# Retiming of the later RWKV chunk steps (inverse levels, state chain and output tail) in the interleaved lane schedule

A Trainium2 kernel in raw Bass, reviewed for correctness before it was run.

## The reference

~~~python
import jax, jax.numpy as jnp
from jax import lax
import numpy as np
D_MODEL = 2048
BATCH = 1
SEQ = 512
DEPTH = 2
N_MIXERS = 2
BLOCK = 128
NEG_INF = -1e30
RMS_EPS = 1e-6
FOX_HEAD_DIM = 64
FOX_HEADS = D_MODEL // FOX_HEAD_DIM
FOX_WIDTH = FOX_HEADS * FOX_HEAD_DIM
FOX_IN = 4 * FOX_WIDTH + FOX_HEADS
SWA_HEAD_DIM = 64
SWA_Q_HEADS = D_MODEL // SWA_HEAD_DIM
SWA_KV_HEADS = SWA_Q_HEADS // 8
SWA_GROUP = SWA_Q_HEADS // SWA_KV_HEADS
SWA_WINDOW = 128
SWA_WIDTH = SWA_Q_HEADS * SWA_HEAD_DIM
SWA_KV_WIDTH = SWA_KV_HEADS * SWA_HEAD_DIM
SWA_IN = 2 * SWA_WIDTH + 2 * SWA_KV_WIDTH
ROPE_THETA = 500000.0
ROT_DIM = SWA_HEAD_DIM // 4
N_FOX_LAYERS = (DEPTH + 1) // 2
N_SWA_LAYERS = DEPTH // 2
def rmsnorm(x, g):
    x32 = x.astype(jnp.float32)
    y = x32 * lax.rsqrt(jnp.mean(x32 * x32, axis=-1, keepdims=True) + RMS_EPS)
    return (y * g.astype(jnp.float32)).astype(x.dtype)
def partial_rope(x, pos):
    half = ROT_DIM // 2
    inv_freq = ROPE_THETA ** (-jnp.arange(half, dtype=jnp.float32) / half)
    ang = pos[:, None] * inv_freq[None, :]
    cos = jnp.cos(ang)[None, :, None, :]
    sin = jnp.sin(ang)[None, :, None, :]
    x32 = x.astype(jnp.float32)
    x1, x2 = x32[..., :half], x32[..., half:ROT_DIM]
    rot = jnp.concatenate([x1 * cos - x2 * sin, x2 * cos + x1 * sin], axis=-1)
    return jnp.concatenate([rot.astype(x.dtype), x[..., ROT_DIM:]], axis=-1)
def fox_attention(q, k, v, log_f):
    B, S, H, d = q.shape
    nb = S // BLOCK
    scale = d ** -0.5
    c = jnp.cumsum(log_f, axis=1).transpose(0, 2, 1)
    kf = k.astype(jnp.float32)
    key_pos = jnp.arange(S)
    qb = q.reshape(B, nb, BLOCK, H, d).transpose(1, 0, 2, 3, 4)
    cb = c.reshape(B, H, nb, BLOCK).transpose(2, 0, 1, 3)
    def one_block(args):
        qi, ci, i = args
        s = jnp.einsum('bqhd,bkhd->bhqk', qi.astype(jnp.float32), kf) * scale
        s = s + ci[..., None] - c[:, :, None, :]
        qpos = i * BLOCK + jnp.arange(BLOCK)
        mask = key_pos[None, :] <= qpos[:, None]
        s = jnp.where(mask[None, None], s, NEG_INF)
        p = jax.nn.softmax(s, axis=-1).astype(v.dtype)
        return jnp.einsum('bhqk,bkhd->bqhd', p, v)
    out = lax.map(one_block, (qb, cb, jnp.arange(nb)))
    return out.transpose(1, 0, 2, 3, 4).reshape(B, S, H * d)
def swa_attention(q, k, v, sinks):
    B, S = q.shape[:2]
    nb = S // BLOCK
    scale = SWA_HEAD_DIM ** -0.5
    qb = q.reshape(B, nb, BLOCK, SWA_KV_HEADS, SWA_GROUP, SWA_HEAD_DIM)
    def band(t):
        tp = jnp.pad(t, ((0, 0), (BLOCK, 0), (0, 0), (0, 0)))
        tp = tp.reshape(B, nb + 1, BLOCK, SWA_KV_HEADS, SWA_HEAD_DIM)
        return jnp.concatenate([tp[:, :-1], tp[:, 1:]], axis=2)
    kw, vw = band(k), band(v)
    s = jnp.einsum('bnqhgd,bnkhd->bnhgqk', qb.astype(jnp.float32), kw.astype(jnp.float32)) * scale
    t_loc = jnp.arange(BLOCK)[:, None]
    j_loc = jnp.arange(2 * BLOCK)[None, :]
    diff = t_loc + BLOCK - j_loc
    key_abs = (jnp.arange(nb)[:, None, None] - 1) * BLOCK + j_loc[None]
    mask = (diff >= 0)[None] & (diff < SWA_WINDOW)[None] & (key_abs >= 0)
    s = jnp.where(mask[None, :, None, None], s, NEG_INF)
    sink = sinks.astype(jnp.float32).reshape(SWA_KV_HEADS, SWA_GROUP)[None, None, :, :, None, None]
    m = jnp.maximum(jnp.max(s, axis=-1, keepdims=True), sink)
    e = jnp.exp(s - m)
    denom = jnp.sum(e, axis=-1, keepdims=True) + jnp.exp(sink - m)
    p = (e / denom).astype(v.dtype)
    o = jnp.einsum('bnhgqk,bnkhd->bnqhgd', p, vw)
    return o.reshape(B, S, SWA_WIDTH)
def first_inputs(seed: int = 0) -> dict:
    key = jax.random.key(seed)
    ks = jax.random.split(key, 10)
    x = jax.random.normal(ks[0], (BATCH, SEQ, D_MODEL), jnp.float32)
    norm_g = 1.0 + 0.02 * jax.random.normal(ks[1], (DEPTH, D_MODEL), jnp.float32)
    fox_w_in = jax.random.normal(ks[2], (N_FOX_LAYERS, D_MODEL, FOX_IN), jnp.float32) * D_MODEL ** -0.5
    fox_b_f = (jnp.linspace(1.0, 6.0, FOX_HEADS, dtype=jnp.float32)[None, :]
               + 0.1 * jax.random.normal(ks[3], (N_FOX_LAYERS, FOX_HEADS), jnp.float32))
    fox_w_out = jax.random.normal(ks[4], (N_FOX_LAYERS, FOX_WIDTH, D_MODEL), jnp.float32) * FOX_WIDTH ** -0.5
    swa_w_in = jax.random.normal(ks[5], (N_SWA_LAYERS, D_MODEL, SWA_IN), jnp.float32) * D_MODEL ** -0.5
    swa_sinks = 0.5 * jax.random.normal(ks[6], (N_SWA_LAYERS, SWA_Q_HEADS), jnp.float32)
    swa_w_out = jax.random.normal(ks[7], (N_SWA_LAYERS, SWA_WIDTH, D_MODEL), jnp.float32) * SWA_WIDTH ** -0.5
    final_g = 1.0 + 0.02 * jax.random.normal(ks[8], (D_MODEL,), jnp.float32)
    return {"x": x, "norm_g": norm_g, "fox_w_in": fox_w_in, "fox_b_f": fox_b_f,
            "fox_w_out": fox_w_out, "swa_w_in": swa_w_in, "swa_sinks": swa_sinks,
            "swa_w_out": swa_w_out, "final_g": final_g}
def first_block(x, norm_g, fox_w_in, fox_b_f, fox_w_out, swa_w_in, swa_sinks, swa_w_out, final_g):
    B, S, _ = x.shape
    pos = jnp.arange(S, dtype=jnp.float32)
    for i in range(DEPTH):
        h = rmsnorm(x, norm_g[i])
        j = i // N_MIXERS
        if i % N_MIXERS == 0:
            p = h @ fox_w_in[j]
            W = FOX_WIDTH
            q = p[..., :W].reshape(B, S, FOX_HEADS, FOX_HEAD_DIM)
            k = p[..., W:2 * W].reshape(B, S, FOX_HEADS, FOX_HEAD_DIM)
            v = p[..., 2 * W:3 * W].reshape(B, S, FOX_HEADS, FOX_HEAD_DIM)
            gate = p[..., 3 * W:4 * W]
            log_f = jax.nn.log_sigmoid(p[..., 4 * W:].astype(jnp.float32) + fox_b_f[j].astype(jnp.float32))
            y = fox_attention(q, k, v, log_f)
            w_out = fox_w_out[j]
        else:
            p = h @ swa_w_in[j]
            WQ, WK = SWA_WIDTH, SWA_KV_WIDTH
            q = p[..., :WQ].reshape(B, S, SWA_Q_HEADS, SWA_HEAD_DIM)
            k = p[..., WQ:WQ + WK].reshape(B, S, SWA_KV_HEADS, SWA_HEAD_DIM)
            v = p[..., WQ + WK:WQ + 2 * WK].reshape(B, S, SWA_KV_HEADS, SWA_HEAD_DIM)
            gate = p[..., WQ + 2 * WK:]
            q = partial_rope(q, pos)
            k = partial_rope(k, pos)
            y = swa_attention(q, k, v, swa_sinks[j])
            w_out = swa_w_out[j]
        y = y * jax.nn.silu(gate)
        x = x + y @ w_out
    return rmsnorm(x, final_g)
DEPTH_2 = 1
CHUNK = 64
D_RWKV = D_MODEL // 2
D_HGRN = D_MODEL - D_RWKV
RWKV_HEAD = 64
RWKV_HEADS = D_RWKV // RWKV_HEAD
DECAY_RANK = max(32, int(round(1.8 * D_RWKV ** 0.5 / 32)) * 32)
A_RANK = max(32, int(round(1.8 * D_RWKV ** 0.5 / 32)) * 32)
VRES_RANK = max(32, int(round(1.3 * D_RWKV ** 0.5 / 32)) * 32)
HGRN_EXPAND = 128
HGRN_HEADS = D_HGRN // HGRN_EXPAND
HGRN_HEAD_V = D_HGRN // HGRN_HEADS
RWKV_COLS = 4 * D_RWKV + DECAY_RANK + A_RANK
HGRN_COLS = 4 * D_HGRN
IN_COLS = RWKV_COLS + HGRN_COLS
ALPHA = (2 * DEPTH_2) ** 0.25
BETA = (8 * DEPTH_2) ** -0.25
LN_EPS = 1e-5
GN_EPS = 64e-5
RMS_EPS_2 = 1e-5
LB_FLOOR = 1e-30
def _heads(t, n):
    return t.reshape(t.shape[:-1] + (-1, n))
def _layer_norm(x, w, b):
    x = x.astype(jnp.float32)
    mu = jnp.mean(x, -1, keepdims=True)
    var = jnp.mean(jnp.square(x - mu), -1, keepdims=True)
    return (x - mu) * lax.rsqrt(var + LN_EPS) * w + b
def _token_shift(y, mu):
    y_prev = jnp.pad(y, ((0, 0), (1, 0), (0, 0)))[:, :-1]
    return y + mu * (y_prev - y)
def _rwkv7_scan(r, w, k, v, a_vec, b_vec):
    Bsz, T, H, N = r.shape
    def step(S, inp):
        r_t, w_t, k_t, v_t, a_t, b_t = inp
        sa = jnp.einsum('bhij,bhj->bhi', S, a_t)
        S = S * w_t[:, :, None, :] + sa[..., None] * b_t[:, :, None, :] + v_t[..., None] * k_t[:, :, None, :]
        return S, jnp.einsum('bhij,bhj->bhi', S, r_t)
    S0 = jnp.zeros((Bsz, H, N, N), jnp.float32)
    xs = tuple(jnp.moveaxis(t, 1, 0) for t in (r, w, k, v, a_vec, b_vec))
    _, o = lax.scan(step, S0, xs)
    return jnp.moveaxis(o, 0, 1)
def _rwkv7_branch(rw, v_first, w0, w_up, a0, a_up, k_k, k_a, r_k, gn_w, gn_b, v_mix):
    r, k, v, z, wd, ad = jnp.split(
        rw, [D_RWKV, 2 * D_RWKV, 3 * D_RWKV, 4 * D_RWKV, 4 * D_RWKV + DECAY_RANK], axis=-1)
    w_raw = w0 + jnp.tanh(wd) @ w_up
    decay = jnp.exp(-jnp.exp(-jax.nn.softplus(-w_raw) - 0.5))
    a = jax.nn.sigmoid(a0 + ad @ a_up)
    if v_mix is None:
        v_first = v
    else:
        v0, v_down, v_up = v_mix
        v = v + (v_first - v) * jax.nn.sigmoid(v0 + (v @ v_down) @ v_up)
    kk = _heads(k * k_k, RWKV_HEAD)
    kk = kk / jnp.maximum(jnp.sqrt(jnp.sum(kk * kk, -1, keepdims=True)), 1e-12)
    k = k * (1.0 + (a - 1.0) * k_a)
    rh, kh, vh = _heads(r, RWKV_HEAD), _heads(k, RWKV_HEAD), _heads(v, RWKV_HEAD)
    ah = _heads(a, RWKV_HEAD)
    o = _rwkv7_scan(rh, _heads(decay, RWKV_HEAD), kh, vh, -kk, kk * ah)
    mu = jnp.mean(o, -1, keepdims=True)
    var = jnp.mean(jnp.square(o - mu), -1, keepdims=True)
    o = (o - mu) * lax.rsqrt(var + GN_EPS) * _heads(gn_w, RWKV_HEAD) + _heads(gn_b, RWKV_HEAD)
    o = o + jnp.sum(rh * kh * _heads(r_k, RWKV_HEAD), -1, keepdims=True) * vh
    return o.reshape(rw.shape[:-1] + (D_RWKV,)) * jax.nn.silu(z), v_first
def _hgrn2_chunkwise(q, log_f, k, i):
    Bsz, T, H, DK = q.shape
    DV = i.shape[-1]
    NC = T // CHUNK
    def to_chunks(t):
        return jnp.moveaxis(t.reshape(Bsz, NC, CHUNK, H, t.shape[-1]), 1, 0)
    causal = jnp.tril(jnp.ones((CHUNK, CHUNK), bool))[None, :, :, None, None]
    def step(S, inp):
        q_c, lf_c, k_c, i_c = inp
        b = jnp.cumsum(lf_c, axis=1)
        diff = b[:, :, None] - b[:, None, :]
        decay = jnp.where(causal, jnp.exp(jnp.where(causal, diff, 0.0)), 0.0)
        att = jnp.einsum('btshd,bshd->btsh', q_c[:, :, None] * decay, k_c)
        o_intra = jnp.einsum('btsh,bshv->bthv', att, i_c)
        o_inter = jnp.einsum('bthd,bhdv->bthv', q_c * jnp.exp(b), S)
        b_last = b[:, -1]
        k_dec = k_c * jnp.exp(b_last[:, None] - b)
        S = S * jnp.exp(b_last)[..., None] + jnp.einsum('bshd,bshv->bhdv', k_dec, i_c)
        return S, o_intra + o_inter
    S0 = jnp.zeros((Bsz, H, DK, DV), jnp.float32)
    _, o = lax.scan(step, S0, (to_chunks(q), to_chunks(log_f), to_chunks(k), to_chunks(i)))
    return jnp.moveaxis(o, 0, 1).reshape(Bsz, T, H, DV)
def _hgrn2_branch(hg, lb, g_norm_w):
    q, f_raw, i_in, z = jnp.split(hg, 4, axis=-1)
    q = jax.nn.silu(q)
    log_lb = jnp.log(jnp.maximum(lb, LB_FLOOR))
    log_f = jnp.logaddexp(log_lb, jnp.log1p(-lb) + jax.nn.log_sigmoid(f_raw))
    k = (1.0 - lb) * jax.nn.sigmoid(-f_raw)
    o = _hgrn2_chunkwise(_heads(q, HGRN_EXPAND), _heads(log_f, HGRN_EXPAND),
                         _heads(k, HGRN_EXPAND), _heads(i_in, HGRN_HEAD_V))
    o = o * lax.rsqrt(jnp.mean(o * o, -1, keepdims=True) + RMS_EPS_2)
    return o.reshape(hg.shape[:-1] + (D_HGRN,)) * g_norm_w * jax.nn.silu(z)
def second_inputs(seed: int = 0) -> dict:
    key = jax.random.key(seed)
    ks = jax.random.split(key, 24)
    L, L1 = DEPTH_2, DEPTH_2 - 1
    def nrm(k, shape, s):
        return s * jax.random.normal(k, shape, jnp.float32)
    x = nrm(ks[0], (BATCH, SEQ, D_MODEL), 1.0)
    col_scale = jnp.concatenate([
        jnp.ones((2 * D_RWKV,), jnp.float32), jnp.full((D_RWKV,), BETA, jnp.float32),
        jnp.ones((D_RWKV + DECAY_RANK + A_RANK,), jnp.float32),
        jnp.ones((2 * D_HGRN,), jnp.float32), jnp.full((D_HGRN,), BETA, jnp.float32),
        jnp.ones((D_HGRN,), jnp.float32)])
    w_in = nrm(ks[1], (L, D_MODEL, IN_COLS), D_MODEL ** -0.5) * col_scale
    shift_mu = jax.random.uniform(ks[2], (L, RWKV_COLS), jnp.float32)
    ramp = (jnp.arange(D_RWKV, dtype=jnp.float32) / (D_RWKV - 1)) ** 0.85
    w_decay0 = -6.0 + 5.0 * ramp + nrm(ks[3], (L, D_RWKV), 0.1)
    w_decay_up = nrm(ks[4], (L, DECAY_RANK, D_RWKV), 0.3 * DECAY_RANK ** -0.5)
    a0 = nrm(ks[5], (L, D_RWKV), 0.1)
    a_up = nrm(ks[6], (L, A_RANK, D_RWKV), 0.3 * A_RANK ** -0.5)
    k_k = 0.85 + nrm(ks[7], (L, D_RWKV), 0.05)
    k_a = 1.0 + nrm(ks[8], (L, D_RWKV), 0.05)
    r_k = nrm(ks[9], (L, D_RWKV), 0.1)
    ln_x_w = 1.0 + nrm(ks[10], (L, D_RWKV), 0.05)
    ln_x_b = nrm(ks[11], (L, D_RWKV), 0.02)
    v_mix0 = 1.0 + nrm(ks[12], (L1, D_RWKV), 0.1)
    v_mix_down = nrm(ks[13], (L1, D_RWKV, VRES_RANK), D_RWKV ** -0.5)
    v_mix_up = nrm(ks[14], (L1, VRES_RANK, D_RWKV), 0.3 * VRES_RANK ** -0.5)
    lb_logits = nrm(ks[15], (L, D_HGRN), 0.5)
    g_norm_w = 1.0 + nrm(ks[16], (L, D_HGRN), 0.05)
    w_out = nrm(ks[17], (L, D_MODEL, D_MODEL), BETA * D_MODEL ** -0.5)
    ln_w = 1.0 + nrm(ks[18], (L, D_MODEL), 0.05)
    ln_b = nrm(ks[19], (L, D_MODEL), 0.02)
    return {"x": x, "w_in": w_in, "shift_mu": shift_mu, "w_decay0": w_decay0,
            "w_decay_up": w_decay_up, "a0": a0, "a_up": a_up, "k_k": k_k, "k_a": k_a,
            "r_k": r_k, "ln_x_w": ln_x_w, "ln_x_b": ln_x_b, "v_mix0": v_mix0,
            "v_mix_down": v_mix_down, "v_mix_up": v_mix_up, "lb_logits": lb_logits,
            "g_norm_w": g_norm_w, "w_out": w_out, "ln_w": ln_w, "ln_b": ln_b}
def second_block(x, w_in, shift_mu, w_decay0, w_decay_up, a0, a_up, k_k, k_a, r_k, ln_x_w, ln_x_b,
              v_mix0, v_mix_down, v_mix_up, lb_logits, g_norm_w, w_out, ln_w, ln_b):
    out_dtype = x.dtype
    lb_sm = jax.nn.softmax(lb_logits.astype(jnp.float32), axis=0)
    lower_bounds = jnp.cumsum(lb_sm, axis=0) - lb_sm[0]
    h = x.astype(jnp.float32)
    v_first = None
    for l in range(DEPTH_2):
        proj = jnp.einsum('btd,dc->btc', h, w_in[l].astype(jnp.float32))
        rw = _token_shift(proj[..., :RWKV_COLS], shift_mu[l])
        hg = proj[..., RWKV_COLS:]
        v_mix = None if l == 0 else (v_mix0[l - 1], v_mix_down[l - 1], v_mix_up[l - 1])
        o_rwkv, v_first = _rwkv7_branch(rw, v_first, w_decay0[l], w_decay_up[l], a0[l], a_up[l],
                                        k_k[l], k_a[l], r_k[l], ln_x_w[l], ln_x_b[l], v_mix)
        o_hgrn = _hgrn2_branch(hg, lower_bounds[l], g_norm_w[l])
        y = jnp.einsum('btc,cd->btd', jnp.concatenate([o_rwkv, o_hgrn], axis=-1), w_out[l])
        h = _layer_norm(ALPHA * h + y, ln_w[l], ln_b[l])
    return h.astype(out_dtype)
def setup_inputs(seed=0):
    out = dict(first_inputs(seed))
    for name, value in second_inputs(seed + 1).items():
        if name != "x":
            out[name + "_2"] = value
    return out
def reference(
    x, norm_g, fox_w_in, fox_b_f, fox_w_out, swa_w_in, swa_sinks, swa_w_out, final_g, w_in_2,
    shift_mu_2, w_decay0_2, w_decay_up_2, a0_2, a_up_2, k_k_2, k_a_2, r_k_2, ln_x_w_2, ln_x_b_2,
    v_mix0_2, v_mix_down_2, v_mix_up_2, lb_logits_2, g_norm_w_2, w_out_2, ln_w_2, ln_b_2,
):
    x = first_block(
        x, norm_g, fox_w_in, fox_b_f, fox_w_out, swa_w_in, swa_sinks, swa_w_out, final_g,
    )
    return second_block(
        x, w_in_2, shift_mu_2, w_decay0_2, w_decay_up_2, a0_2, a_up_2, k_k_2, k_a_2, r_k_2,
        ln_x_w_2, ln_x_b_2, v_mix0_2, v_mix_down_2, v_mix_up_2, lb_logits_2, g_norm_w_2,
        w_out_2, ln_w_2, ln_b_2,
    )
_drawn_inputs = setup_inputs
def setup_inputs(seed=0):
    import zlib
    import numpy as np
    out = dict(_drawn_inputs(seed))
    spreads = {}
    factors = {'norm_g': 6.604,
     'swa_sinks': 34.329,
     'final_g': 2.683,
     'w_decay_up_2': 8.0,
     'a0_2': 7.577,
     'a_up_2': 2.82,
     'k_k_2': 45.332,
     'k_a_2': 6.186,
     'ln_x_w_2': 20.57,
     'ln_x_b_2': 47.664,
     'g_norm_w_2': 15.595,
     'ln_b_2': 2.809}
    for name, (base, spread) in spreads.items():
        noise = np.random.default_rng([zlib.crc32(name.encode()), seed]).standard_normal(out[name].shape)
        drawn = base * np.exp(spread * noise) if base else spread * noise
        out[name] = __import__('jax').numpy.asarray(drawn.astype(out[name].dtype))
    for name, factor in factors.items():
        out[name] = (out[name] * factor).astype(out[name].dtype)
    return out
~~~

## The kernel before

This version failed with a data race:

~~~text
RaceCondition: Single-core race (core 0)
WRITE(mc) without proper synchronization with prior op READ(mc) which is PE instruction #8961, but this WRITE is only synchronized with PE instructions through #8951.
Prior Instruction I-11812 :  PE Matmult wait:S[chunk_out_act]>=17 out=[dt.float32@bank5_set:[[512, 128], [1, 128]]] in=[dt.float32@mc_set+21617:[[22080, 128], [1, 128]], dt.float32@mc_set+11761:[[22080, 128], [1, 128]]] start_tensor_calc=True stop_tensor_calc=False tile_size=(128, 128) tile_position=(0, 0) 
Current Instruction I-24871 : DVE TensorTensor wait:S[dve_step]>=458 out=[dt.float32@mc_set+10993:[[22080, 128], [256, 4], [1, 128]]] in=[dt.float32@mb_set+12800:[[16384, 128], [1, 512]], dt.float32@mb_set+9216:[[16384, 128], [1, 512]]] op=AluOpType.mult  update:S[a_and_r]++1
~~~

Parts that the change does not touch are left out, as marked.

~~~python
from contextlib import ExitStack
import numpy as np
import concourse.bass as bass
from concourse import mybir
F32 = mybir.dt.float32
F32R = mybir.dt.float32r
BF16 = mybir.dt.bfloat16
U8 = mybir.dt.uint8
ALU = mybir.AluOpType
ACT = mybir.ActivationFunctionType
AX_X = mybir.AxisListType.X
P = 128
D = 2048
SEQ = 512
TT = SEQ // P
KT = D // P
N = 512
HD = 64
GROUPS = D // N
GH = N // HD
HEADS = D // HD
PAIRS = HEADS // 2
RW = 1024
CH = 128
NCH = SEQ // CH
LEVELS = 7
SUB = 32
SUBS = CH // SUB
FIRST_LEVEL = 5
ROWS = 2 * NCH * SUBS * SUB // P
MAT_STRIDE = SUBS * (SUB * CH + SUB)
RANK = 64
ROT = 8
ALPHA = 2.0 ** 0.25
NEG = -1e30
RMS_EPS = 1e-6
LN_EPS = 1e-5
GN_EPS = 64e-5
HGRN_EPS = 1e-5
LB_FLOOR = 1e-30
LB_SCALE = 2.0 ** 90
EXP_HALF = float(np.exp(-0.5))
BLOCK_SLOTS = KT // 2
FOX0, OUT0 = 0, PAIRS
KV = OUT0 + GROUPS
# ... lines 46 to 48 left out
WA = RW0 + 1
UNITS = 8
OUT2 = RW0 + 2 * UNITS + 1
BLOCKS = OUT2 + GROUPS
SLOT0 = [8 * b if b <= WA else 8 * b - 6 for b in range(BLOCKS)]
TOTAL_SLOTS = SLOT0[-1] + 2 * BLOCK_SLOTS
Y_ORDER = [*range(UNITS - 1), *range(UNITS, 2 * UNITS - 1), UNITS - 1, 2 * UNITS - 1]
NR, NH, LEAD = 5, 3, 2
UNITS0 = 8 * PAIRS
WORDS = 54848
# ... lines 59 to 62 left out
def build(nc, a, out):
    with ExitStack() as ctx:
        def sb(name, shape, dt=F32):
            return ctx.enter_context(nc.sbuf_tensor(name, shape, dt))
        def sem(name):
            return ctx.enter_context(nc.semaphore(name))
        def twin(name, words):
            with nc.sbuf_tensor(name, [P, words], F32) as plain:
# ... lines 71 to 75 left out
        banks = [ctx.enter_context(nc.psum_tensor(f"bank{b}", [P, N], F32)) for b in range(8)]
# ... lines 77 to 102 left out
        CONSTS = 6 * 16
# ... lines 104 to 112 left out
        def programs():
# ... lines 114 to 116 left out
            HI_AT, AREA_AT = NR * 1024, (NR + NH) * 1024
# ... lines 118 to 197 left out
            S_BANK, T_BANK, O_BANK = (banks[4], banks[5]), banks[6], banks[7]
            NORMAL = (1, 2, 4, 6, 8, 10, 12, 14, 16, 18)
            FIRST = (7, 8, 9, 10, 11, 12, 13, 14, 16, 18)
            LAST = (1, 2, 3, 4, 5, 6, 7, 8, 9, 10)
# ... lines 202 to 792 left out
                            if b == SWA0 and s == 0:
                                dve.wait_ge(rope_in, 32)
                                for t in range(TT):
                                    dve.wait_ge(bank_free[t], KV + 1)
                                rope(dve, st, kvtok[:, :, 0:4 * HD].rearrange("p t (h d) -> p t h d", h=GROUPS), GROUPS
                                     ).then_inc(krope, 1)
                                dve.wait_ge(krope, 1)
                            if (b - SWA0) % 2 == 1 and b < OUT1:
                                if s == 1:
                                    swa_turned_dve(dve, g)
                                for k in swa_steps(g, s):
                                    swa_step_dve(dve, st, g, k)
                            elif g >= 1:
                                if s == 0:
                                    for p in range(4):
                                        dve.wait_ge(wsig, 4 * (g - 1) + p + 1)
                                        dve.tensor_tensor(sgate[:, p, :], sgate[:, p, :], sgs[:, p % 2, :], ALU.mult
                                                          ).then_inc(wgate, 1)
                                for k in swa_steps(g - 1, 8 + s):
                                    swa_step_dve(dve, st, g - 1, k)
                                for p in swa_y_steps(g - 1, 8 + s):
                                    swa_y_dve(dve, g - 1, p)
                        if s == BLOCK_SLOTS - 1:
                            if b < OUT0:
                                fox_take(dve, st, b)
                            elif OUT0 <= b < KV or b >= OUT1:
                                n = b - (OUT0 if b < KV else OUT1)
                                dve.wait_ge(res_in[n % 2], 16 * (n // 2 + 1 + 2 * (b >= OUT1)))
                                for t in range(TT):
                                    dve.wait_ge(gemm_done, 4 * b + t + 1)
                                    to = xb[n % 2][:, t, :]
                                    dve.tensor_tensor(to, banks[t][:], to, ALU.add).then_inc(bank_free[t], 1)
                            elif b >= SWA0 and (b - SWA0) % 2 == 0:
                                for t in (1, 3):
                                    dve.wait_ge(gemm_done, 4 * b + t + 1)
                                    dve.tensor_scalar(qtok[:, t, :], banks[t][:], rstd8[:, t:t + 1], None, ALU.mult
                                                      ).then_inc(bank_free[t], 1)
                                for t in (0, 2):
                                    dve.wait_ge(bank_free[t], b + 1)
                                for t in (1, 3):
                                    dve.wait_ge(bank_free[t], b + 1)
                                rope(dve, st, qtok.rearrange("p t (h d) -> p t h d", h=GH), GH).then_inc(q_rot, 1)
                                if g:
                                    dve.wait_ge(k_turned, g)
                                dve.tensor_copy(kdup.rearrange("p t (h d) -> p t h d", h=2),
                                                kvtok[:, :, g * HD:(g + 1) * HD].unsqueeze(2).broadcast_to([P, TT, 2, HD])
                                                ).then_inc(kd_ready, 1)
                            elif b >= SWA0:
                                dve.wait_ge(rb_ready, 2)
                                for p in range(4):
                                    dve.wait_ge(gemm_done, 4 * b + p + 1)
                                    dve.tensor_tensor(sgate[:, p, :], banks[p][:], rb, ALU.mult).then_inc(bank_free[p], 1)
            def first_sp(sp):
                for i in range(KT // 2):
                    if i < 3:
                        sp.dma_start(w_raw[:, i, :, :], a["w1"][i].rearrange("p (k n) -> p k n", k=2)).then_inc(w_full[i], 16)
                    sp.dma_start(x_chan[:, 2 * i:2 * i + 2, :], a["xt"][:, 2 * i:2 * i + 2, :]).then_inc(x_in[i], 16)
                for to, frm in ((ident[:], "ident"), (identb[:], "identb"), (maskb[:], "maskb"), (small[:, 12:16], "eps"),
                                (tril4[:], "tril4"), (lmaskt[:], "lmaskt")):
                    sp.dma_start(to, a[frm]).then_inc(consts_in, 16)
                for s in range(3, SLOT0[RW0]):
                    if s >= NR:
                        sp.wait_ge(w_free, s - NR + 2)
                    sp.dma_start(w_raw[:, s % NR, :, :], a["w1"][s].rearrange("p (k n) -> p k n", k=2)
                                 ).then_inc(w_full[s % NR], 16)
            def first_pool(pool):
                pool.dma_start(gains_t[:], a["gains_t"]).then_inc(gains_in, 16)
                pool.wait_ge(x_in[2], 16)
                pool.dma_start(w_f, a["w_f"]).then_inc(par_in, 16)
                pool.dma_start(b_f[0:HEADS, :], a["b_f"]).then_inc(par_in, 16)
                pool.dma_start(sinkb, a["sinks"].broadcast_to([P, HEADS])).then_inc(par_in, 16)
                pool.dma_start(cos_, a["cos"]).then_inc(rope_in, 16)
                pool.dma_start(sin_, a["sin"]).then_inc(rope_in, 16)
                x_rows, x1_rows, x2_rows = [a[k].rearrange("(t p) n -> p t n", p=P) for k in ("x", "x1", "x2")]
                pool.wait_ge(fc_ready, 2)
                for c in range(PAIRS):
                    if c:
                        pool.wait_ge(s_done, 8 * c)
                    for e in range(2):
                        for i in range(2):
                            row, frm = (1 - e) * HD + i, HEADS * i + 2 * c + e
                            pool.dma_start(k_sums[row:row + 1, e, :], f_c[frm:frm + 1, :]).then_inc(fc_in, 16)
                    for raw, to, taken in ((q_raw32, q_both, bank_free[0]), (k_raw32, k_twice, bank_free[1])):
                        pool.wait_ge(taken, FOX0 + c + 1)
                        for e in range(2):
                            hs = slice(e * HD, (e + 1) * HD)
                            at = slice((1 - e) * HD, (2 - e) * HD) if to is k_twice else hs
                            pool.tensor_copy(to[at, e, :], raw[hs, :]).then_inc(qk_copied, 1)
                pool.wait_ge(s_done, 8 * PAIRS)
                pool.dma_start(xb[0], x_rows[:, :, 0:N]).then_inc(res_in[0], 16)
                pool.wait_ge(pv_done, HEADS)
                pool.dma_start(xb[1], x_rows[:, :, N:2 * N]).then_inc(res_in[1], 16)
                for n in range(GROUPS):
                    for t in range(TT):
                        pool.wait_ge(bank_free[t], OUT0 + n + 1)
                    pool.dma_start(x1_rows[:, :, n * N:(n + 1) * N], xb[n % 2]).then_inc(x1_stored, 16)
                    if n < 2:
                        pool.wait_ge(x1_stored, 16 * (n + 1))
                        pool.wait_ge(x1_sq, 4 * n + 4)
                        pool.wait_ge(x1_turned, 4 * n + 4)
                        pool.dma_start(xb[n], x_rows[:, :, (n + 2) * N:(n + 3) * N]).then_inc(res_in[n], 16)
                pool.wait_ge(x1_stored, 16 * GROUPS)
                pool.wait_ge(y_lo_ready, 2 * KT)
                for n in range(2):
                    pool.dma_start(xb[n], x1_rows[:, :, n * N:(n + 1) * N]).then_inc(res_in[n], 16)
                second_params(pool)
                for n in range(GROUPS):
                    for t in range(TT):
                        pool.wait_ge(bank_free[t], OUT1 + n + 1)
                    pool.dma_start(x2_rows[:, :, n * N:(n + 1) * N], xb[n % 2]).then_inc(x1_stored, 16)
                    if n < 2:
                        pool.wait_ge(x1_stored, 16 * (GROUPS + n + 1))
                        pool.wait_ge(x1_sq, KT + 4 * n + 4)
                        pool.wait_ge(x1_turned, KT + 4 * n + 4)
                        pool.dma_start(xb[n], x1_rows[:, :, (n + 2) * N:(n + 3) * N]).then_inc(res_in[n], 16)
                pool.wait_ge(x1_stored, 16 * 2 * GROUPS)
            KIND = [("rw", 0), ("wa", 0), ("rw", 1)]
            for i in range(UNITS - 2):
                KIND += [("hg", i), ("rw", i + 2)]
            KIND += [("hg", i) for i in (UNITS - 2, UNITS - 1)] + [("out", n) for n in range(GROUPS)]
            assert RW0 + len(KIND) == BLOCKS and KIND[OUT2 - RW0] == ("out", 0)
            BLOCK_OF = {kind: RW0 + i for i, kind in enumerate(KIND)}
            hc = Carve(mb[:])
            hqs, hf, hi_, hz, hk, hb, hl, he, hkd, hkdtm, hitm = [hc(SEQ) for _ in range(11)]
            mix, att = [hc(SEQ) for _ in range(2)], hc(NCH, CH)
            hs_, o_tm = hc(P), hc(TT, P)
            hss, hroot, hrstd, hgl = [hc(NCH) for _ in range(4)]
            osum, ovar, oroot, orstd = [hc(TT * 2) for _ in range(4)]
            gexp, lbc = hc(2, NCH), hc(UNITS, 8)
            assert hc.at <= 8192
            ho, hqe = hi_, hf
            x3 = mb[:, 0:8192].rearrange("p (t n) -> p t n", t=TT)
            hc.at = 8192
            t_at = hc.at
            cs_, cc, ep, em, ea, asg, kk, sqk, sg = [hc(SEQ) for _ in range(9)]
            c3 = sg
            rsh, ksh = hc(SEQ), hc(SEQ)
            vs, zs, ft = hc(2, SEQ), hc(2, SEQ), hc(SEQ)
            raw = mb[:, t_at:t_at + 4 * (SEQ + 1)].rearrange("p (j s) -> p j s", j=4)
            scr = mb[:, t_at + 4 * (SEQ + 1):t_at + 8 * SEQ + 4].rearrange("p (j s) -> p j s", j=4)
            xr = [mb[:, t_at + TT * N * i:t_at + TT * N * (i + 1)].rearrange("p (t n) -> p t n", t=TT) for i in range(2)]
            gb = [mb[:, t_at + 2 * TT * N + N * i:t_at + 2 * TT * N + N * (i + 1)] for i in range(2)]
            zs_split = mb_split[:, t_at + 13 * SEQ:t_at + 15 * SEQ].rearrange("p (j s) -> p j s", j=2)
            vs_split = mb_split[:, t_at + 11 * SEQ:t_at + 13 * SEQ].rearrange("p (j s) -> p j s", j=2)
            hz_split, hkdtm_split = mb_split[:, 3 * SEQ:4 * SEQ], mb_split[:, 9 * SEQ:10 * SEQ]
            rc_ = Carve(area, SEQ)
            up, wa, reset = rc_(RW), rc_(SEQ), rc_(SEQ)
            par, mu, wa_mu, hpar, omka = rc_(UNITS, 7), rc_(UNITS, 4), rc_(1), rc_(UNITS, 2), rc_(UNITS)
            par_end = rc_.at
            ar, bt, kt_ = rc_(NCH, 2, P), rc_(SEQ), rc_(SEQ)
            vtm, btm, ktm = rc_(TT, P), rc_(TT, P), rc_(TT, P)
            ln_at = rc_.at
            m8, xt, xw = rc_(2 * NCH, 4 * P), rc_(2 * NCH, P), rc_(2 * NCH, P)
            y0, yb, yt = [rc_(ROWS, SUB) for _ in range(3)]
            ub = xw.rearrange("p q n -> p (q n)").rearrange("p (j i) -> p j i", i=SUB)
            r0s, us, stbd, stmp = rc_(P), rc_(P), rc_(P), rc_(P)
            stats, mv, lroot, lrstd, lshift = rc_(TT, 4, 6), rc_(TT, 2), rc_(TT), rc_(TT), rc_(TT)
            ln_w, ln_b = area[:, ln_at:ln_at + D], area[:, ln_at + D:ln_at + 2 * D]
            bones = bmask = small[:, 16:16 + P]
            W0, A0, K_K, K_A, R_K, GNW, GNB = range(7)
            LB, OML, LLB, L1M = 4, 5, 6, 7
            rstdA = rstd8
            rp_in, lb_ex, lb_dv = sem("rw_params_in"), sem("lb_act"), sem("lb_dve")
            sh_ready, z_sig, kk_ready, kk_sq = sem("shifted"), sem("z_sigmoid"), sem("kk_ready"), sem("kk_squared")
            cc_ready, kk_norm, exps_ready = sem("decay_sums"), sem("kk_normed"), sem("decay_exps")
            rkr_ready, ar_ready, bk_ready, copies_ready = sem("rkr_ready"), sem("a_and_r"), sem("b_and_k"), sem("b_and_k_copied")
            wa_ready = sem("wa_ready")
            d_done, d_free = sem("d_bank_done"), sem("d_bank_free")
            c_pe, c_act, c_dve = sem("chunk_products"), sem("chunk_out_act"), sem("chunk_out_dve")
            m8_zeroed, inv_zeroed = sem("m8_zeroed"), sem("inv_zeroed")
            a_out, ub_in, inv_step, yb_out, xt_in = (sem("a_stored"), sem("sub_blocks_in"), sem("inv_step"), sem("inv_stored"),
                                                     sem("xt_in"))
            held, eye_in = sem("held"), sem("eye_in")
            o_var, o_root, o_ready = sem("o_var"), sem("o_root"), sem("o_ready")
            y_rw, y_rw_hi, y_rw_lo, y_rw_st = sem("rw_y"), sem("rw_y_high"), sem("rw_y_low"), sem("rw_y_stored")
            h_in, h_sig, h_qs, h_lf, h_ln = sem("h_in"), sem("h_sigmoid"), sem("h_q_ready"), sem("h_log_in"), sem("h_log_out")
            h_b, h_exp, h_dif, h_lexp, h_mix = sem("h_sums"), sem("h_exps"), sem("h_level_in"), sem("h_level_exp"), sem("h_mix")
            h_kd, h_s, h_o, h_root, h_ready = sem("h_kd"), sem("h_state"), sem("h_o_out"), sem("h_root"), sem("h_ready")
            y_h, y_h_hi, y_h_lo, y_h_st = sem("h_y"), sem("h_y_high"), sem("h_y_low"), sem("h_y_stored")
            y_in = [sem(f"y_in{i}") for i in range(KT // 2 - 1)]
            x2_in = [sem("x2_in0"), sem("x2_in1")]
            x2_ready, ln_in, ln_var, ln_root, ln_mid = sem("x2_ready"), sem("ln_in"), sem("ln_var"), sem("ln_root"), sem("ln_mid")
            ln_scaled, ln_times, ln_ready, ln_out = sem("ln_scaled"), sem("ln_times"), sem("ln_ready"), sem("out_stored")
            ln_added = sem("ln_added")
            LANE0 = RW0 + 2
            STATE = 4 + 3 * (LEVELS - FIRST_LEVEL)
            CHUNK_K = STATE + 3 * NCH - 1
            PART_B, CHUNKS = 8, 12
            END = CHUNKS + CHUNK_K
            def rw_at(u, k):
                i = k - CHUNKS
                late = 0 if u else 5
                if k < PART_B:
                    return (128 * u - 54 if u else 7) + 2 * k
                if k < CHUNKS:
                    return 120 * u + 16 + late + 2 * (k - PART_B)
                begin = 120 * u + 26 + late
                if i < 4:
                    return begin + 2 * i
                if i < STATE:
                    return begin + 65 + 5 * (i - 4) // 2
                if i < CHUNK_K:
                    return begin + 80 + 5 * (i - STATE) // 2
                return begin + 108 + 3 * (i - CHUNK_K)
            def hg_at(h, m):
                rate = {UNITS - 2: 23, UNITS - 1: 20}.get(h, 45)
                return 64 * (BLOCK_OF["hg", h] + 1 - LANE0) + 1 + m * rate // 10
            RW_K, HG_M = END + 6, 27
            AT = {}
            for u in range(UNITS):
                for k in range(RW_K):
                    AT.setdefault(rw_at(u, k), ([], []))[0].append((u, k))
                for m in range(HG_M):
                    AT.setdefault(hg_at(u, m), ([], []))[1].append((u, m))
            def lane_steps(b, points=range(8 * BLOCK_SLOTS)):
                for point in points:
                    rw, hg = AT.get(64 * (b - LANE0) + point, ((), ())) if b >= LANE0 else ((), ())
                    yield from (("rw", u, k) for u, k in rw)
                    yield from (("hg", u, k) for u, k in hg)
            D_BANK = banks[7]
            D_USES = {("rw", k): 1 for k in (0, 1, 2, END + 3)}
            D_USES |= {("hg", m): 1 for m in (0, *range(8, 16), 17, 24)} | {("hg", m): 1 + (m < 21) for m in range(18, 22)}
            D_BEFORE, D_INDEX = {}, {}
            for b in range(LANE0, BLOCKS):
                for lane, u, k in lane_steps(b):
                    if (lane, k) in D_USES:
                        D_INDEX[lane, u, k] = len(D_INDEX)
                        D_BEFORE[lane, u, k] = sum(D_USES[x, z] for x, _, z in D_BEFORE)
            assert len(D_INDEX) == UNITS * len(D_USES)
            def d_claim(pe, *key):
                if D_BEFORE[key]:
                    pe.wait_ge(d_free, D_BEFORE[key])
            def d_wait(eng, *key):
                eng.wait_ge(d_done, D_INDEX[key] + 1)
            def d_out(eng, *key):
                eng.wait_ge(d_free, D_BEFORE[key] + D_USES[key[0], key[2]])
            CHUNK = [("V", 6, "act"), ("N", 6, "dve"), ("B", 6, "act"), ("K", 6, "act")]
            CHUNK += [(f"G{q}", 4 + q % 2, "dve") for q in range(2 * NCH)]
            for lv in range(FIRST_LEVEL, LEVELS):
                for what, eng in (("X", "act"), ("W", "act"), ("T", "dve")):
                    CHUNK += [(f"{what}{lv}{p}", 4 + p, eng) for p in range(2)]
                    if (what, lv) == ("W", LEVELS - 1):
                        CHUNK += [("R0", 6, "act")]
            for c in range(NCH):
                CHUNK += [(f"R{c}", 6, "act")] * (c > 0) + [(f"U{c}", 4, "dve"), (f"O{c}", 5, "act")]
                CHUNK += [(f"S{c}", 6, "dve")] * (c < NCH - 1)
            C_BANK = {name: banks[b] for name, b, _ in CHUNK if b}
            C_SEM = {"pe": c_pe, "act": c_act, "dve": c_dve}
            def c_count(who, name):
                names = [x for x, bank, eng in CHUNK if (bank if who == "pe" else eng == who)]
                return len(names), names.index(name) + 1
            def c_wait(eng, who, n, name):
                rate, upto = c_count(who, name)
                if n >= 0:
                    eng.wait_ge(C_SEM[who], rate * n + upto)
            def halves(x, lv):
                v = x.rearrange("p q (n x t) -> p q n x t", x=2, t=1 << lv)
                return v[:, :, :, 0, :], v[:, :, :, 1, :]
            def level_mask(lv):
                m = lmaskt[:, lv:lv + 1, :]
                m = halves(m, lv)[1] if lv < LEVELS else m
                return m.broadcast_to([P, NCH, *m.shape[2:]])
            def four(x):
                return x.rearrange("p (q n) -> p q n", q=4)
            def keep_where(dve, to, mask, frm):
                dve.sem_inc(held, 1)
                return dve.copy_predicated(to, mask, frm)
            def turn4(pe, bank, x, n=TT):
                for t in range(n):
                    mm = pe.transpose(bank[:, t * P:(t + 1) * P], x[:, t * P:(t + 1) * P], ident[:])
                return mm
            def rw_pe(pe, u, k):
                s, cols = u % 2, slice(u * P, (u + 1) * P)
                if ("rw", k) in D_USES:
                    d_claim(pe, "rw", u, k)
                if k in (0, 1):
                    if u == 0:
                        pe.wait_ge(wa_ready, 2)
                    rank = slice(k * RANK, (k + 1) * RANK)
                    pe.matmul(D_BANK[:], up[rank, cols], wa[rank, :], start=True, stop=True).then_inc(d_done, 1)
                if k == 2:
                    pe.wait_ge(kk_sq, u + 1)
                    pe.matmul(D_BANK[:], bones, sqk, start=True, stop=True).then_inc(d_done, 1)
                if k == PART_B:
                    c_wait(pe, "act", u - 1, f"R{NCH - 1}")
                    turn4(pe, C_BANK["V"], vs[:, s, :]).then_inc(c_pe, 1)
                if k == PART_B + 1:
                    pe.wait_ge(rkr_ready, u + 1)
                    c_wait(pe, "act", u, "V")
                    pe.matmul(C_BANK["N"][:], bones, sqk, start=True, stop=True).then_inc(c_pe, 1)
                if k == PART_B + 2:
                    pe.wait_ge(bk_ready, 2 * u + 2)
                    c_wait(pe, "dve", u, "N")
                    turn4(pe, C_BANK["B"], em, NCH - 1).then_inc(c_pe, 1)
                if k == PART_B + 3:
                    c_wait(pe, "act", u, "B")
                    turn4(pe, C_BANK["K"], ksh, NCH - 1).then_inc(c_pe, 1)
                if CHUNKS <= k < END:
                    chunk_pe(pe, u, k - CHUNKS)
                if k == END + 3:
                    pe.wait_ge(o_ready, u + 1)
                    for t in range(TT):
                        mm = pe.transpose(D_BANK[:, t * P:(t + 1) * P], o_tm[:, t, :], ident[:])
                    mm.then_inc(d_done, 1)
            def chunk_pe(pe, u, i):
                if i < 4:
                    if i == 0:
                        pe.wait_ge(copies_ready, 2 * u + 2)
                        pe.wait_ge(ar_ready, u + 1)
                        c_wait(pe, "dve", u - 1, f"U{NCH - 1}")
                        c_wait(pe, "act", u - 1, f"O{NCH - 1}")
                    else:
                        c_wait(pe, "dve", u, f"G{2 * i - 1}")
                    tk = slice(i * P, (i + 1) * P)
                    for half, x in enumerate((bt, kt_)):
                        for h in range(2):
                            hs = slice(h * HD, (h + 1) * HD)
                            mm = pe.matmul(C_BANK[f"G{2 * i + h}"][:, 2 * P * half:2 * P * (half + 1)], x[hs, tk],
                                           ar[hs, i, :, :].rearrange("p x t -> p (x t)"), start=True, stop=True)
                            if half:
                                mm.then_inc(c_pe, 1)
                elif i < STATE:
                    lv, part = FIRST_LEVEL + (i - 4) // 3, (i - 4) % 3
                    for p in range(2):
                        mats = range(4 * p, 4 * p + 4)
                        if part == 0:
                            if lv == FIRST_LEVEL:
                                pe.wait_ge(xt_in, 16 * (u + 1))
                                c_wait(pe, "dve", u, f"G{2 * NCH - 1}")
                            else:
                                c_wait(pe, "dve", u, f"T{lv - 1}{p}")
                            for q in mats:
                                mm = pe.transpose(C_BANK[f"X{lv}{p}"][:, q % 4 * P:(q % 4 + 1) * P], xt[:, q, :], ident[:])
                        elif part == 1:
                            c_wait(pe, "act", u, f"X{lv}{p}")
                            to = halves(four(C_BANK[f"W{lv}{p}"][:]), lv)[0]
                            for q in mats:
                                mm = pe.matmul(to[:, q % 4], m8[:, q, 0:P], halves(xw, lv)[0][:, q], start=True, stop=True)
                        else:
                            c_wait(pe, "act", u, f"W{lv}{p}")
                            to = halves(four(C_BANK[f"T{lv}{p}"][:]), lv)[1]
                            for q in mats:
                                mm = pe.matmul(to[:, q % 4], xw[:, q, :], halves(xt, lv)[1][:, q], start=True, stop=True)
                        mm.then_inc(c_pe, 1)
                    if i == STATE - 2:
                        chunk_r(pe, u, 0)
                elif i % 3 == 1:
                    c = (i - STATE) // 3
                    c_wait(pe, "dve", u, f"T{LEVELS - 1}{c // 2}")
                    c_wait(pe, "act", u, f"R{c}")
                    for h in range(2):
                        hs = slice(h * HD, (h + 1) * HD)
                        mm = pe.matmul(C_BANK[f"U{c}"][:, hs], xt[:, 2 * c + h, :], r0s[:, hs], start=True, stop=True)
                    mm.then_inc(c_pe, 1)
                elif i % 3 == 2:
                    c = (i - STATE) // 3
                    c_wait(pe, "dve", u, f"U{c}")
                    if c:
                        c_wait(pe, "act", u, f"O{c - 1}")
                    else:
                        c_wait(pe, "dve", u, f"T{LEVELS - 1}1")
                    bank = C_BANK[f"O{c}"]
                    if c:
                        pe.matmul(bank[:, 0:P], ar[:, c, 1, :], stbd, start=True, stop=False)
                    for h in range(2):
                        hs = slice(h * HD, (h + 1) * HD)
                        pe.matmul(bank[:, hs], m8[:, 2 * c + h, P:2 * P], us[:, hs], start=(c == 0), stop=False)
                        mm = pe.matmul(bank[:, hs], m8[:, 2 * c + h, 3 * P:4 * P], vtm[:, c, hs], start=False,
                                       stop=(c == 0 or h == 1))
                    mm.then_inc(c_pe, 1)
                    if c < NCH - 1:
                        bank = C_BANK[f"S{c}"]
                        pe.matmul(bank[:, 0:P], btm[:, c, :], us, start=True, stop=False)
                        pe.matmul(bank[:, 0:P], ktm[:, c, :], vtm[:, c, :], start=False, stop=True).then_inc(c_pe, 1)
                else:
                    c = (i - STATE + 1) // 3
                    c_wait(pe, "dve", u, f"S{c - 1}")
                    chunk_r(pe, u, c)
            def chunk_r(pe, u, c):
                if c == 0:
                    c_wait(pe, "act", u, "K")
                bank = C_BANK[f"R{c}"]
                if c:
                    pe.matmul(bank[:, 0:P], ar[:, c, 0, :], stbd, start=True, stop=False)
                for h in range(2):
                    hs = slice(h * HD, (h + 1) * HD)
                    mm = pe.matmul(bank[:, hs], m8[:, 2 * c + h, 2 * P:3 * P], vtm[:, c, hs], start=(c == 0),
                                   stop=(c == 0 or h == 1))
                mm.then_inc(c_pe, 1)
            def hg_pe(pe, h, m):
                if ("hg", m) in D_USES:
                    d_claim(pe, "hg", h, m)
                if m == 0:
                    pe.wait_ge(h_in, 4 * h + 4)
                    turn4(pe, D_BANK, hi_).then_inc(d_done, 1)
                if 8 <= m < 16:
                    lv = m - 8
                    if lv < LEVELS:
                        pe.wait_ge(h_mix, 14 * h + 2 * lv + 2)
                    lhs, rhs = (mix[lv % 2], mix[lv % 2]) if lv < LEVELS else (hk, hqs)
                    to, frm = four(D_BANK[:]), four(rhs)
                    if lv < LEVELS:
                        to, frm = halves(to, lv)[1], halves(frm, lv)[1]
                    for c in range(NCH):
# ... lines 1197 to 1307 left out
            def chunk_act(act, u, i):
                if 4 <= i < STATE and (i - 4) % 3 < 2:
                    lv, part = FIRST_LEVEL + (i - 4) // 3, (i - 4) % 3
                    for p in range(2):
# ... lines 1312 to 1316 left out
                        act.activation(to, frm, ACT.Copy).then_inc(c_act, 1)
                if i == STATE - 2 or i >= STATE + 2 and i % 3 == 0:
                    c = 0 if i == STATE - 2 else (i - STATE + 1) // 3
                    c_wait(act, "pe", u, f"R{c}")
                    act.activation(r0s, C_BANK[f"R{c}"][:, 0:P], ACT.Copy).then_inc(c_act, 1)
                if i >= STATE and i % 3 == 2:
                    c = (i - STATE) // 3
                    c_wait(act, "pe", u, f"O{c}")
                    act.activation(o_tm[:, c, :], C_BANK[f"O{c}"][:, 0:P], ACT.Copy).then_inc(c_act, 1)
# ... lines 1326 to 1545 left out
            def chunk_dve(dve, st, u, i):
                if i < 4:
                    if u == i == 0:
                        dve.wait_ge(inv_zeroed, 16)
                    for q in (2 * i, 2 * i + 1):
                        c_wait(dve, "pe", u, f"G{q}")
                        keep_where(dve, m8[:, q, :], tril4[:], C_BANK[f"G{q}"][:]).then_inc(c_dve, 1)
                elif i < STATE:
                    lv = FIRST_LEVEL + (i - 4) // 3
                    for p in range(2) if i % 3 == 0 else ():
# ... lines 1556 to 1558 left out
                elif i % 3 == 1:
                    c = (i - STATE) // 3
                    c_wait(dve, "pe", u, f"U{c}")
                    dve.tensor_copy(us, C_BANK[f"U{c}"][:, 0:P]).then_inc(c_dve, 1)
                elif i % 3 == 2:
                    c = (i - STATE) // 3
                    if c < NCH - 1:
                        c_wait(dve, "pe", u, f"S{c}")
# ... lines 1567 to 1873 left out
def kernel(**inputs):
# ... lines 1875 to 1922 left out
    arrays = {
# ... lines 1924 to 1932 left out
        "eps": np.tile(np.array([[RMS_EPS, LN_EPS, GN_EPS, HGRN_EPS]], np.float32), (P, 1)),
# ... lines 1934 to 1936 left out
        "reset": np.tile((np.arange(SEQ) % CH != 0).astype(np.float32)[None], (P, 1)),
# ... lines 1938 to 1940 left out
    for name, v in arrays.items():
        v = np.ascontiguousarray(v)
        given[f"in_{name}"] = v
        a[name] = nc.dram_tensor(f"in_{name}", v.shape, mybir.dt.from_np(v.dtype), kind="ExternalInput").ap()
    a["x1"] = nc.dram_tensor("x1", [SEQ, D], F32).ap()
    a["x2"] = nc.dram_tensor("x2", [SEQ, D], F32).ap()
    a["y2"] = nc.dram_tensor("y2", [2, KT, P, SEQ], F32R).ap()
    a["mats"], a["inv"] = [nc.dram_tensor(k, [2 * NCH * MAT_STRIDE], F32).ap() for k in ("mats", "inv")]
    out = nc.dram_tensor("out_0", [SEQ, D], F32, kind="ExternalOutput").ap()
# ... lines 1950 to 1953 left out
~~~

## The change

The kernel spreads the RWKV-7 and HGRN-2 steps over numbered points between the GEMM matmuls, and PE, ACT and DVE walk the same order. The change issues the later part of each RWKV unit three points sooner: the two inverse levels, the chain of states and the output tail. The first step of each unit's output tail then comes ahead of the next unit's second part, which refills the shared `ar` operand. The arithmetic, buffers and semaphores stay as they are.

~~~diff
--- before.py
+++ after.py
@@ -989,12 +989,12 @@
                 begin = 120 * u + 26 + late
                 if i < 4:
                     return begin + 2 * i
                 if i < STATE:
-                    return begin + 65 + 5 * (i - 4) // 2
+                    return begin + 62 + 5 * (i - 4) // 2
                 if i < CHUNK_K:
-                    return begin + 80 + 5 * (i - STATE) // 2
-                return begin + 108 + 3 * (i - CHUNK_K)
+                    return begin + 77 + 5 * (i - STATE) // 2
+                return begin + 105 + 3 * (i - CHUNK_K)
             def hg_at(h, m):
                 rate = {UNITS - 2: 23, UNITS - 1: 20}.get(h, 45)
                 return 64 * (BLOCK_OF["hg", h] + 1 - LANE0) + 1 + m * rate // 10
             RW_K, HG_M = END + 6, 27
~~~

## The check

The check is the build for the chip, then a run in the instruction-level simulator with its race detector on. The run must end, and the outputs must be finite and agree with the reference within bounds. The ways it can end:

A. it passes
B. a data race: two accesses to the same memory (SBUF, PSUM or DRAM) that nothing orders, a PSUM bank conflict among them
C. a semaphore race: a wait that different increments can meet, or an increment or clear that is not ordered with a wait and can change what the wait sees
D. deadlock or hang: instructions wait on each other for ever, whether the build finds the cycle, the simulator stops, or the run times out
E. NaN or inf turns up in an output or on the way
F. wrong values: finite, but they differ from the reference by more than the check allows
G. a read of memory that was never written or still holds another tile's data, or an access out of bounds
H. the build refuses the kernel: no space, an operand or instruction that the hardware rules do not allow, or a check of the builder such as low-precision accumulation
I. the chip stops the program with an error

## The review, before the run

**The reported race.** `ar` is `rc_(NCH, 2, P)`. The late write covers one 128-word half of each of four 256-word groups at 10993. Its inputs are `rsh` (mb 12800) and `ep` (mb 9216), so it fills `ar[:, :, 1, :]`, and `ar` starts at 10865. The earlier read at 11761 is then `ar[:, 3, 1, :]`. It goes to bank 5 with `chunk_out_act>=17`, which makes it the first matmul of O3 in unit 0 (O2 is the 17th ACT output). The write belongs to unit 1.

DVE was ordered only through PE #8951, ten instructions before O3. That fits U3, whose product DVE copies into `us`. DVE learns that O3 is done through ACT's `o_tm` copy, and the output statistics need that copy.

**Old points.** STATE=10, CHUNK_K=21, END=33. Unit 0 has begin = 26+5 = 31.
- U3 sat at 133, O3 at 31+80+25 = 136 and END at 139.
- Unit 1's k=8 and k=9 sit at 136 and 138.
- DVE therefore refilled `ar` before reaching END. An `ar` write after the N take would already have been ordered by PE, so the write is at k=8, or at k=9 ahead of that take.

**New points.** Unit 0 now has U3 at 130, O3 at 133 and END at 136.
- Unit 1's k=8 is also at 136. `AT` is filled with `for u in range(UNITS)` outermost, so (0,33) precedes (1,8), and `lane_steps` yields them in that order.
- For u≥1, O3 is at 120u+128 and END at 120u+131. The next k=8 is at 120u+136, a margin of five points.
- The tie at 136 is the narrowest place. It holds only if DVE waits for ACT's O3 at END itself; END+1 is at 139, too late. PE waits `o_ready` at END+3 and the semaphores are `o_var`, `o_root`, `o_ready`. This fits statistics begun on DVE at END, the root on ACT at END+1 and normalising on DVE at END+2.

**Other operands refilled by the next unit.**
- `vtm`: O3 reads it, and ACT rewrites it after PE's V transpose, which follows O3 in PE order. Safe.
- `m8`: DVE writes after the G products, which PE issues later still. Safe.
- Banks 4 and 5: G0 waits for U3 on DVE and O3 on ACT of the previous unit. Bank 6: V waits for ACT's R3. Safe.
- `xw`/`ub` and `xt`: the first level still waits `xt_in >= 16*(u+1)`. An earlier issue costs a PE stall, not stale data.
- `o_tm`: the first O write of unit u is at 120u+108. The previous END+3 is at 120u+20, or at 145 for unit 0 against 228. Safe.

**D bank.** Moving END+3 changes its order against HGRN steps. `D_BEFORE` and `D_INDEX` are rebuilt from the same `lane_steps`, so the counts follow. Unit 4's END+3 is now at 620, `hg` 3 m=24 at 621 and END+4 at 623. If the transpose were consumed only at END+4, PE could block there. The visible chunk consumers work at the same step as PE. Unit 7 also had HGRN claims between END+3 and END+4 in the old schedule (983 and 985 against 983..986), so this is not a new kind of interleaving.

**Changed order inside the tail.** For u≥1, END+1 now precedes k=8, END+2 precedes k=9 and END+3 precedes k=10. A temporary shared with unit u+1 would matter here. The candidate is `c3 = sg`, whose decay use most likely belongs to the early steps, at or before 128u+88. `gexp`, `vs` and `zs` each have two slots. Most state-chain reads only move earlier, which helps the refills.

**End of the lane.** Unit 7's END+5 moves from 989 to 986, still well ahead of slot 7 of the first out block (1016). Shapes, dtypes, initialisation and numerics do not change.

**Least trusted place.** The tie at point 136, with the DVE code at END and k=8 out of view.

Chances: A 75%, B 13%, C 1%, D 5%, E 1%, F 3%, G 1%, H 1%, I 0%.

Forecast: A

## The result

The version passed the check. It also gave the right result on a Trainium2 chip.

## Why

**The race in the version before.** The late write at `mc` 10993, with inputs at `mb` 12800 (`rsh`) and 9216 (`ep`), fills `ar[:, :, 1, :]` and signals `a_and_r`. The earlier read at 11761 is `ar[:, 3, 1, :]`, and its wait `chunk_out_act>=17` is unit 0's O2 copy. That makes it the first matmul of O3 in unit 0: `pe.matmul(bank[:, 0:P], ar[:, c, 1, :], stbd, start=True, stop=False)`. DVE was synchronized only through PE #8951, and the read is #8961.

**Why only unit 0.** The term `late = 0 if u else 5` shifts unit 0's chunk steps by five points, but does not shift unit 1's `120 * u + 16 + late`.

| | O3 | END | next unit's k=8 |
|---|---|---|---|
| unit 0, before | 136 | 139 | 136 |
| unit 0, after | 133 | 136 | 136 |
| unit u≥1, before | 120u+131 | 120u+134 | 120u+136 |
| unit u≥1, after | 120u+128 | 120u+131 | 120u+136 |

For later units END already came before k=8. Unit 0 was the exception.

**What orders it now.** No semaphore was added. Unit 0's last chunk step and its END step now stand ahead of unit 1's second part in DVE's program; END+1, at 139, does not. At the tie at 136, `for u in range(UNITS)` is the outer loop that fills `AT`, so (0, END) is yielded before (1, 8). When DVE takes the output statistics it must wait for ACT's `o_tm` copy, and ACT's `c_wait(act, "pe", u, f"O{c}")` stands behind O3 on PE. DVE thus learns that O3 is done before it overwrites `ar`. The DVE lines for END and k=8 are left out, so the exact step of the wait and of the write is inferred. The two runs agree with it: the old order raced, the new one does not.

**What small slip would break it.** A shift of two points would put END at 137, behind k=8 at 136. If the write is at k=8 the same race would return (not run). Filling `AT` with `u` inside, or yielding higher units first, would undo the tie in the same way (not run).

**The earlier start of the inverse levels.** Level 5 now begins at begin+62 and still waits `pe.wait_ge(xt_in, 16 * (u + 1))`. At that wait an issue too soon stalls PE; it does not read a stale `xt`. A much larger shift could deadlock: if level 5 stood ahead of the G steps, PE would wait there for DVE's G7 copy, which needs a G product that PE would issue only later (not run).

**The D bank.** Unit 4's END+3 moves from 623 to 620, so it now precedes `hg` 3 m=24 at 621. `D_BEFORE` and `D_INDEX` are counted over the same `lane_steps`, so claims and waits change together. Hard-coded counts would have been wrong here.

**Drift between the two strides.** Early steps k<8 of unit u+1 run on a stride of 128 points, the tail of unit u on 120. For u=6 the early steps lie at 842 to 856, while END moves from 854 to 851 and END+1 from 857 to 854. The tail and the early steps interleave in a new order there. The users of `sg`, alias `c3`, are left out. The run found no fault in the new order, but it does not show by which waits the order holds.

**Not settled.** The evidence does not show at which step DVE writes `ar`, nor whether a shift of one or two points would have been enough.

## On a chip

The Trainium skill's page "Trainium Architecture — The Big Picture" says the engines run in parallel and synchronize only through semaphores. The schedule points order the steps only within an engine's program, so the repair holds on a chip because of the waits reached along that program. The reported Trainium2 run gave the right result, but it is not shown how many runs were made.

## The review in hindsight

The forecast was right. The step that decided it was "`AT` is filled with `for u in range(UNITS)` outermost, so (0,33) precedes (1,8)", together with unit 0's END at 136 and the inference that DVE waits for ACT's O3 copy at END.

Two real flaws remain, both harmless. For `o_tm` the review says "the first O write of unit u is at 120u+108", with 228 for unit 1. That is the old offset: with 77 it is 120u+26+79 = 120u+105, so 225. The margin stays wide.

For `c3 = sg` it says "at or before 128u+88" and stops there. It did not compare this with the tail at 120u+131. The difference is 8u-43, which is +5 at u=6, so unit 7's early steps overlap unit 6's tail, and the change reorders them. Working out `rw_at` for the last units would have shown this as a second doubtful place.

## What to carry to other kernels

When a race comes from one program position being ahead of another, work out the positions for every trip, the first with its special offset and the last after any drift between strides; here only unit 0 had END behind the next unit's k=8. Where the repair makes two steps share a point, find the line that breaks the tie. A move in a schedule adds no wait: ask which existing semaphore wait now comes before the overwrite. Counts built from the schedule itself follow such a move.
